# A change to a kernel

A Trainium2 kernel in raw Bass. Each change is traced through the code before it is run; then its result is given, and at the end why.

## The inputs

From the reference program:

~~~python
D_MODEL = 1024
BATCH = 1
SEQ = 256
DEPTH = 2
CTX_LEN = 256
GRID_W = 64
N_MIXERS = 2
N_HEADS = 8
HEAD_DIM = 64
V_DIM = 2 * HEAD_DIM
QK_WIDTH = N_HEADS * 2 * HEAD_DIM
V_WIDTH = N_HEADS * V_DIM
ROPE_THETA = 10000.0
ROPE_PAIRS = HEAD_DIM // 4
N_FOURIER_GROUPS = 4
FOURIER_GROUP = D_MODEL // N_FOURIER_GROUPS
D_FF = 2816
N_MOD = 9
Q_BLOCK = 128
EPS = 1e-6
N_ATTN_LAYERS = (DEPTH + N_MIXERS - 1) // N_MIXERS
N_FOURIER_LAYERS = DEPTH // N_MIXERS
DEPTH_2 = 1
CHUNK = 64
SB_BLOCK = 128
SB_HEADS = 8
SB_HEAD_DIM = 64
SB_WIDTH = SB_HEADS * SB_HEAD_DIM
RET_HEADS = 8
RET_QK_DIM = 64
RET_V_DIM = 128
RET_QK_WIDTH = RET_HEADS * RET_QK_DIM
RET_V_WIDTH = RET_HEADS * RET_V_DIM
IN_COLS = 3 * SB_WIDTH + 2 * RET_QK_WIDTH + 2 * RET_V_WIDTH
N_BRANCHES = 2
ROPE_BASE = 10000.0
N_GROUPS = 4
EXPERTS_PER_GROUP = 4
N_EXPERTS = N_GROUPS * EXPERTS_PER_GROUP
TOP_K_IN_GROUP = 2
D_FF_EXPERT = 512
_drawn_inputs = setup_inputs
def setup_inputs(seed=0):
    out = dict(first_inputs(seed))
    for name, value in second_inputs(seed + 1).items():
        if name != "x":
            out[name + "_2"] = value
    return out
def setup_inputs(seed=0):
    import zlib
    import numpy as np
    out = dict(_drawn_inputs(seed))
    spreads = {}
    factors = {'attn_q_g': 3.68,
     'attn_k_g': 4.026,
     'attn_lam_q1': 3.816,
     'attn_lam_k1': 5.071,
     'attn_lam_q2': 3.929,
     'attn_lam_k2': 8.0,
     'norm_mix_g_2': 2.679,
     'b_gate_2': 6.304,
     'ret_norm_g_2': 5.062,
     'norm_ffn_g_2': 3.184,
     'b_group_router_2': 4.149,
     'b_expert_router_2': 4.061,
     'norm_final_g_2': 2.841}
    for name, (base, spread) in spreads.items():
        noise = np.random.default_rng([zlib.crc32(name.encode()), seed]).standard_normal(out[name].shape)
        drawn = base * np.exp(spread * noise) if base else spread * noise
        out[name] = __import__('jax').numpy.asarray(drawn.astype(out[name].dtype))
    for name, factor in factors.items():
        out[name] = (out[name] * factor).astype(out[name].dtype)
    return out
~~~

## The kernel

This version passes the check below. Parts that the changes do not touch are left out, as marked.

~~~python
from contextlib import ExitStack
import numpy as np
import concourse.bass as bass
from concourse import mybir
F32 = mybir.dt.float32
F32R = mybir.dt.float32r
ALU = mybir.AluOpType
ACT = mybir.ActivationFunctionType
AX_X = mybir.AxisListType.X
P = 128
D = 1024
KD = D // P
SEQ = 256
CTX = 256
BOTH = SEQ + CTX
# ... lines 16 to 19 left out
U = 4
HEADS = 8
LAM_INIT = 0.2
THIRDS = (8, 8, 6)
# ... lines 24 to 32 stand in the diff
DEC_W = SEQ + P
CONST = {}
_at = 0
for _name, _n in (("ident", P), ("ones", P), ("blk64", P), ("rot16", P), ("rot32", P), ("after", P),
# ... lines 37 to 53 left out
        at, n = CONST[name]
# ... lines 55 to 66 left out
    before = (i[:, None] < i[None, :]).astype(np.float32)
# ... lines 68 to 98 left out
    for name, rounds, nk in stream():
# ... lines 100 to 102 left out
def stream():
    def ffn(name):
        for t, size in enumerate(THIRDS):
            yield f"{name}.up{t}", 2 * size // U, KD
            yield f"{name}.down{t}", KD // U, size
# ... lines 108 to 128 left out
def build(nc, t, out):
# ... lines 130 to 134 left out
    with ExitStack() as ctx:
        place = [((nc.sbuf_base + 63) // 64) * 64]
        def sb(name, width, dt=F32, parts=P, at=None):
            where = place[0] if at is None else at
            if at is None:
                place[0] += 32 * -(-width // 8)
                assert place[0] <= 229344 - 32, (name, place[0])
            return nc.alloc_sbuf_tensor_at(name, [parts, width], dt, offset=where)
        def sem(name):
            return ctx.enter_context(nc.semaphore(name))
        SLOT = KD * P
        raw = sb("raw", U * SLOT)
        hi_at = place[0]
# ... lines 148 to 150 left out
        nhi_at = place[0]
# ... lines 152 to 155 left out
        csil = sb("csil", 16)
# ... lines 157 to 163 left out
        rs = sb("rs", BOTH)
        rv_ = sb("rv_", BOTH)
        rstd = sb("rstd", BOTH)
        nt = sb("nt", 2 * BOTH)
        sg = sb("sg", 2 * BOTH)
        hf = sb("hf", 2 * BOTH)
# ... lines 170 to 180 stand in the diff
                self.at = start
            def __call__(self, name, width, dt=F32, parts=P):
                x = sb(name, width, dt, parts, at=self.at)
                self.at += 32 * -(-width // 8)
                assert self.at <= 229344 - 32, (name, self.at)
                return x
        A = At(region)
# ... lines 188 to 207 left out
        A = At(region)
# ... lines 209 to 211 left out
        A = At(region)
# ... lines 213 to 217 left out
        rvt = A("rvt", 2 * D)
        rg = A("rg", KD * SEQ)
        gates = A("gates", 16 * SEQ)
        wz = A("wz", 5 * 2 * DEC_W)
# ... lines 222 to 228 stand in the diff
        wr = A("wr", KD * 20)
        rbias = A("rbias", 20)
        lg = A("lg", 2 * 20)
        tiny = A("tiny", 2 * 64)
        cmbT = A("cmbT", SEQ, parts=N_EXPERTS)
        yt_out = sb("yt_out", 2 * D, at=region)
        ps = ctx.enter_context(nc.psum_tensor("ps", [P, 8 * 512], F32))
        def bank(b, n=512, first=0, parts=slice(0, P)):
            return ps[parts, 512 * b + first:512 * b + first + n]
        modps = bank(7).rearrange("p (b c) -> p b c", c=2)
        landed = [sem(f"landed{u}") for u in range(U)]
        hi_ready = sem("hi_ready")
        lo_ready = sem("lo_ready")
        slab_done = sem("slab_done")
        evacuated = sem("evacuated")
        sg_ready = sem("sg_ready")
        hhi_ready = sem("hhi_ready")
        hlo_ready = sem("hlo_ready")
# ... lines 247 to 253 stand in the diff
        sq_ready = sem("sq_ready")
        sq_used = sem("sq_used")
        var_ready = sem("var_ready")
        rstd_ready = sem("rstd_ready")
        nt_ready = sem("nt_ready")
        nhi_ready = sem("nhi_ready")
        nlo_ready = sem("nlo_ready")
        in_x = sem("in_x")
        in_vec = sem("in_vec")
        in_const = sem("in_const")
        vec_turned = sem("vec_turned")
        cols_ready = sem("cols_ready")
        csil_ready = sem("csil_ready")
        eps_ready = sem("eps_ready")
        dve_link = sem("dve_link")
        act_link = sem("act_link")
        out_done = sem("out_done")
        x_rows_turned = sem("x_rows_turned")
        x_turned = sem("x_turned")
        fin_turned = sem("fin_turned")
        fin_copied = sem("fin_copied")
# ... lines 275 to 293 left out
        def const(name, cols_=None):
            at, n = CONST[name]
            return cst[:, at:at + (n if cols_ is None else cols_)]
# ... lines 297 to 306 left out
        def run(eng, rounds, body, peel_first=False):
            first = 0
            if peel_first and rounds > 1:
                body(0, False)
                first = 1
            if rounds - 1 - first >= 2:
                with eng.Fori(first, rounds - 1) as i:
                    body(i, False)
            else:
                for i in range(first, rounds - 1):
                    body(i, False)
            body(rounds - 1, True)
        NORMS = ["l0n0", "l0n1", "l0n2", "l1n0", "l1n1", "l1n2", "mix", "ffn", "final"]
        S = {}
        def stage_sem(name):
            if name not in S:
                S[name] = sem(name)
# ... lines 324 to 336 left out
        block = ctx.enter_context(nc.Block())
        @block.sync
# ... lines 339 to 363 stand in the diff
                    r0, rounds, _ = ph[f"{name}.up{th}"]
                    cuts = MOD_CUTS[th] if mods else (0, rounds)
                    for i0, i1 in zip(cuts, cuts[1:]):
                        def up(i):
# ... lines 368 to 397 stand in the diff
                sp.dma_start(lamv[:, 64 * i:64 * i + 64], t[name][0:1, :].to_broadcast([P, 64])).then_inc(S["in_lam"], 16)
            plain("v", w, 2 * KD)
            plain("wo", t["attn_w_o"][0], 0)
            ffn("l0f2", t["ffn2_w_gu"][0], t["ffn2_w_d"][0])
            ffn("l1f1", t["ffn1_w_gu"][1], t["ffn1_w_d"][1])
            plain("fourier", t["fourier_w"][0], 0)
            sp.wait_ge(evacuated, 4 * ph["fourier"][0])
            sp.dma_start(dft[:, :], t["dft"]).then_inc(S["in_dft"], 16)
# ... lines 406 to 411 left out
            for h in range(HEADS):
                if h < 2:
                    sp.wait_ge(evacuated, 4 * ph["sbq"][0])
                else:
                    sp.wait_ge(S["rw_done"], h - 1)
                sp.dma_start(decay[:, (h % 2) * DEC_W:(h % 2 + 1) * DEC_W], t["decay"][:, h * DEC_W:(h + 1) * DEC_W]).then_inc(S[f"in_dec{h % 2}"], 16)
            plain("retout", t["w_ret_out_2"][0], 0)
            plain("wout", t["w_out_2"][0], 0)
            sp.wait_ge(S["mix_lo"], KD)
            sp.dma_start(wr[:, :].rearrange("p (k n) -> p k n", k=KD)[:, :, 0:4], k128(t["w_group_router_2"][0])).then_inc(S["in_router"], 16)
            sp.dma_start(wr[:, :].rearrange("p (k n) -> p k n", k=KD)[:, :, 4:20], k128(t["w_expert_router_2"][0])).then_inc(S["in_router"], 16)
            sp.dma_start(rbias[:, 0:4], t["b_group_router_2"][0:1, :].to_broadcast([P, 4])).then_inc(S["in_rbias"], 16)
            sp.dma_start(rbias[:, 4:20], t["b_expert_router_2"][0:1, :].to_broadcast([P, 16])).then_inc(S["in_rbias"], 16)
            sp.dma_start(sel[:, :], t["expert_rows"]).then_inc(S["in_sel"], 16)
            r0 = ph["moe"][0]
            with sp.Fori(0, N_EXPERTS) as e:
                for i in range(2):
                    for u in range(U):
                        w = t["w_exp_up_2"] if u % 2 else t["w_exp_gate_2"]
                        src = w.rearrange("l e (k p) n -> p (l e) k n", p=P)[:, bass.ds(e, 1), :, (2 * i + u // 2) * P:(2 * i + u // 2 + 1) * P]
                        slab(4 * e + (r0 + i), u, KD, src.rearrange("p a k n -> p (a k) n"))
                for i in range(2):
                    for u in range(U):
                        c = U * i + u
                        src = t["w_exp_down_2"].rearrange("l e (k p) n -> p (l e) k n", p=P)[:, bass.ds(e, 1), :, c * P:(c + 1) * P]
                        slab(4 * e + (r0 + 2 + i), u, 4, src.rearrange("p a k n -> p (a k) n"))
            sp.wait_ge(fin_copied, KD)
            for h in range(2):
                sp.dma_start(out[0, h * P:(h + 1) * P, :], yt_out[:, h * D:(h + 1) * D]).then_inc(out_done, 16)
            sp.wait_ge(out_done, 32)
        @block.scalar
        def _(act):
# ... lines 444 to 448 left out
            def split_hi(r, u, nk, wait_done=True):
                act.wait_ge(landed[u], 16 * r + 16)
                if wait_done:
                    act.wait_ge(slab_done, U * (r - 1) + u + 1)
                nc.scalar.activation(hi[:, u * SLOT:u * SLOT + nk * P], raw[:, u * SLOT:u * SLOT + nk * P], ACT.Copy).then_inc(hi_ready, 1)
            def plain(name, side=None, squares=None):
                r0, rounds, nk = ph[name]
                def body(i, last):
                    for u in range(U):
# ... lines 458 to 461 left out
                        n_k = next_nk(name) if last else nk
# ... lines 463 to 471 left out
            def hidden_pair(r, p, T, j, split0, split1):
                act.wait_ge(slab_done, U * r + 2 * p + 2)
                nc.scalar.activation(sg[:, p * BOTH:p * BOTH + T], bank(2 * p, T), ACT.Silu).then_inc(sg_ready, 1)
                split0()
                act.wait_ge(evacuated, U * r + 2 * p + 2)
                nc.scalar.activation(chunk(hhi, j, part=tok(T)), hf[:, p * BOTH:p * BOTH + T], ACT.Copy).then_inc(hhi_ready, 1)
                split1()
            def ffn(name, T, squares=None):
                for th, size in enumerate(THIRDS):
                    key = f"{name}.up{th}"
                    r0, rounds, nk = ph[key]
                    def up(i, last):
                        n_k = next_nk(key) if last else nk
                        for p in range(2):
                            hidden_pair(i + r0, p, T, 2 * i + p, lambda: split_hi(i + (r0 + 1), 2 * p, n_k),
                                        lambda: split_hi(i + (r0 + 1), 2 * p + 1, n_k))
                    run(act, rounds, up)
                    plain(f"{name}.down{th}", squares=squares if th == len(THIRDS) - 1 else None)
# ... lines 490 to 493 left out
                    act.wait_ge(sq_used, KD * s + k - 1)
                nc.scalar.activation(sq[:, (k % 2) * BOTH:(k % 2) * BOTH + T], chunk(xs, k, part=tok(T)), ACT.Square).then_inc(sq_ready, 1)
# ... lines 496 to 503 stand in the diff
                        nc.scalar.activation(full[:, k * SEQ:(k + 1) * SEQ], src, ACT.Identity, bias=shift(k)[0]).then_inc(S["xf_ready"], 1)
                    halves = list(zip(shift(k), (T - SEQ, 0)))
                    for b, at in halves:
                        ins = nc.scalar.activation(chunk(nhi, k, part=slice(BOTH - T + at, BOTH - T + at + SEQ)), src[:, at:at + SEQ], ACT.Identity, bias=b)
                    ins.then_inc(nhi_ready, 1)
            def norm(s, T, shift, full=None):
                norm_root(s, T)
                norm_hi(s, T, shift, full)
            def mod_shift(sets, s):
                return lambda k: [modc[:, 72 * c + 24 * s + k:72 * c + 24 * s + k + 1] for c in sets]
# ... lines 514 to 517 left out
            for name, src in rows:
                n = src.shape[0] * src.shape[1] // P
                act.dma_start(vrow[VEC[name]:VEC[name] + n, 0:P], src.rearrange("a (k p) -> (a k) p", p=P)).then_inc(in_vec, 16)
            for half in range(2):
                for name, src in (("q_g", t["attn_q_g"]), ("k_g", t["attn_k_g"])):
                    act.dma_start(vrow[VEC[name]:VEC[name] + 1, 64 * half:64 * half + 64], src).then_inc(in_vec, 16)
            act.dma_start(vrow[VEC["sub_g"]:VEC["sub_g"] + 1, 0:P], t["attn_sub_g"]).then_inc(in_vec, 16)
# ... lines 525 to 533 stand in the diff
            nc.scalar.activation(rootc[:, :], epsc[:, :], ACT.Sqrt)
# ... lines 535 to 545 stand in the diff
            plain("q")
            plain("v")
# ... lines 548 to 556 left out
            for h in range(HEADS):
# ... lines 558 to 566 left out
                for b in range(2):
                    nc.scalar.activation(aT[:, 512 * b:512 * b + 512], bank(b), ACT.Copy).then_inc(S["at_copied"], 1)
# ... lines 569 to 573 left out
            nc.scalar.activation(x_half(nhi), oT[:, :].rearrange("p (k n) -> p k n", k=KD), ACT.Copy).then_inc(S["on_hi"], 1)
# ... lines 575 to 580 left out
            for i in range(8):
                act.wait_ge(S["y_done"], i + 1)
                nc.scalar.activation(yt[:, 512 * i:512 * i + 512], bank(i % 4), ACT.Copy).then_inc(S["y_copied"], 1)
            for c in range(KD):
                act.wait_ge(S["f_done"], c + 1)
                nc.scalar.activation(chunk(nhi, c, part=X_COLS), bank(4 + c % 4, SEQ), ACT.Copy).then_inc(S["f_hi"], 1)
# ... lines 587 to 595 left out
            for c in range(4):
# ... lines 597 to 606 left out
                nc.scalar.activation(chunk(nhi, c, part=slice(0, SEQ)), bank(2 * (c % 2), SEQ), ACT.Copy).then_inc(S["sb_hi"], 1)
# ... lines 608 to 612 left out
            for h in range(HEADS):
                act.wait_ge(S["mix_full"], h + 1)
                nc.scalar.activation(chunk(nhi, h, part=X_COLS), yr[:, h * SEQ:(h + 1) * SEQ], ACT.Copy).then_inc(S["ro_hi"], 1)
            plain("sbout")
            plain("retout")
            for c in range(KD):
                act.wait_ge(S["gate_raw"], c + 1)
                nc.scalar.activation(chunk(nhi, c, part=X_COLS), gates[:, c * SEQ:(c + 1) * SEQ], ACT.Copy).then_inc(S["mix_hi"], 1)
# ... lines 621 to 627 left out
            for b in range(N_EXPERTS // 2):
                act.wait_ge(S["cmb_ps"], 2 * b + 2)
                nc.scalar.activation(cmb[:, 512 * b:512 * b + 512], bank(4 + b % 4), ACT.Copy).then_inc(S["cmb_done"], 1)
            r0 = ph["moe"][0]
            def expert(e, last):
                for i in range(2):
                    n_k = KD if i == 0 else 4
# ... lines 635 to 646 left out
        def _(dve):
# ... lines 648 to 653 left out
            def split_lo(r, u, nk):
                dve.wait_ge(hi_ready, U * r + u + 1)
                s = slice(u * SLOT, u * SLOT + nk * P)
                v.tensor_tensor(lo[:, s], raw[:, s], hi[:, s].bitcast(F32), ALU.subtract).then_inc(lo_ready, 1)
            def plain(name, evac, mods=False, side=None):
# ... lines 659 to 671 stand in the diff
                    for i in range(rounds):
                        body(i, i == rounds - 1)
                else:
                    run(dve, rounds, body)
            def rows_pairs(name, evac, side=None):
                r0, rounds, nk = ph[name]
                for i in range(rounds):
                    for p in range(2):
                        dve.wait_ge(slab_done, U * (r0 + i) + 2 * p + 2)
                        evac(p, 2 * i + p)
                        for u in (2 * p, 2 * p + 1):
# ... lines 683 to 703 stand in the diff
                up = bank(2 * p + 1, T)
                if not (isinstance(h, int) and h < 2):
                    dve.wait_ge(hlo_ready, h - 1)
                if weigh is not None:
                    dve.wait_ge(slab_done, U * r + 2 * p + 2)
                    v.tensor_tensor(f, up, weigh, ALU.mult).then_inc(S["cu_ready"], 1)
                    up = f
                    dve.wait_ge(S["cu_ready"], h + 1 - moe_h0)
                dve.wait_ge(sg_ready, h + 1)
                v.tensor_tensor(f, sg[:, p * BOTH:p * BOTH + T], up, ALU.mult).then_inc(evacuated, 2)
                split0()
                dve.wait_ge(hhi_ready, h + 1)
                v.tensor_tensor(chunk(hlo, j, part=tok(T)), f, chunk(hhi, j, part=tok(T)).bitcast(F32), ALU.subtract).then_inc(hlo_ready, 1)
# ... lines 717 to 746 stand in the diff
                    for i, (col_, at) in enumerate(zip(g, (T - SEQ, 0))):
                        x = chunk(xs, c, part=slice(BOTH - T + at, BOTH - T + at + SEQ))
                        ins = v.scalar_tensor_tensor(out=x, in0=bank(u, SEQ, at), scalar=col_, in1=x, op0=ALU.mult, op1=ALU.add)
                    ins.then_inc(evacuated, 1)
                return evac
            def gates_of(sets, s):
                return lambda c: [gcol[:, bass.ds(24 * k + 8 * s + c, 1)] for k in sets]
            def norm_var(s, T):
                dve.wait_ge(sq_used, KD * s + KD)
                v.tensor_scalar(rs[:, 0:T], bank(4, T), 1.0 / D, EPS, ALU.mult, ALU.add).then_inc(var_ready, 1)
                dve.wait_ge(var_ready, 2 * s + 1)
                v.reciprocal(rv_[:, 0:T], rs[:, 0:T]).then_inc(var_ready, 1)
            def norm_apply(s, T, gain, shift):
# ... lines 760 to 779 left out
            def mod_gain(sets, s):
                return lambda k: [acol[:, 24 * c + 8 * s + k:24 * c + 8 * s + k + 1] for c in sets]
            def mod_shift(sets, s):
                return lambda k: [modc[:, 72 * c + 24 * s + k:72 * c + 24 * s + k + 1] for c in sets]
# ... lines 784 to 787 left out
            def take_mod(sets, l, b0, b1, last=True):
                for i, (k, cond) in enumerate(sets):
                    ins = v.tensor_tensor(modc[:, 72 * k + b0:72 * k + b1], modps[:, 72 * l + b0:72 * l + b1, cond],
                                          cols[:, B_MOD + 72 * l + b0:B_MOD + 72 * l + b1], ALU.add)
                    if i == len(sets) - 1:
                        ins.then_inc(mod_copied, 1)
                    else:
                        link(ins)
            def gain_cols(sets, l, s):
                for k, _ in sets:
                    link(v.scalar_tensor_tensor(out=acol[:, 24 * k + 8 * s:24 * k + 8 * s + 8],
                                                in0=modc[:, 72 * k + 24 * s + 8:72 * k + 24 * s + 16], scalar=1.0,
                                                in1=cols[:, VEC["norm_g"] + 24 * l + 8 * s:VEC["norm_g"] + 24 * l + 8 * s + 8],
                                                op0=ALU.add, op1=ALU.mult))
            def gate_cols(sets, s):
                for k, _ in sets:
# ... lines 804 to 824 stand in the diff
            v.tensor_copy(cols[:, :], bank(6, N_COLS)).then_inc(cols_ready, 1)
            for i in range(8):
                dve.wait_ge(x_rows_turned, i + 1)
                half, tc = i % 2, i // 2
# ... lines 829 to 853 stand in the diff
                return evac
            plain("k", keep(lambda c: qk[:, bass.ds(c * QKW + SEQ, BOTH)], BOTH))
            plain("q", keep(lambda c: qk[:, bass.ds(c * QKW, SEQ)], SEQ))
            def keep_v(p, c):
                for h in range(2):
                    dst = vv[:, 2 * h * D:2 * (h + 1) * D].rearrange("p (t n) -> p t n", t=2)[:, :, c * 2 * P:(c + 1) * 2 * P]
# ... lines 860 to 868 left out
            for i, name in enumerate(("q_g", "k_g")):
                v.tensor_scalar(rotg[:, i * P:(i + 1) * P], const("rot16"), col(name), None, ALU.mult).then_inc(S["rotg_ready"], 1)
            for h in range(HEADS):
# ... lines 872 to 875 left out
                v.tensor_scalar(tq[:, :], ps[:, 6 * 512 + SEQ:8 * 512], 1.0 / 64, EPS, ALU.mult, ALU.add).then_inc(S["qk_var"], 1)
# ... lines 877 to 895 left out
            for h in range(HEADS):
# ... lines 897 to 899 left out
                for q in range(2):
# ... lines 901 to 903 left out
                    v.scalar_tensor_tensor(out=e0, in0=e1, scalar=rsum2[:, 2 * q + 1:2 * q + 2], in1=e0, op0=ALU.mult, op1=ALU.add).then_inc(S["a_done"], 1)
# ... lines 905 to 1049 left out
            def expert(e, last):
                for i in range(2):
                    n_k = KD if i == 0 else 4
# ... lines 1053 to 1075 left out
        def _(pe):
# ... lines 1077 to 1112 left out
            def rounds_of(i0, i1, body):
                if i1 - i0 > 1:
                    with pe.Fori(i0, i1) as i:
                        body(i)
                elif i1 > i0:
                    body(i0)
            def plain(name, T=SEQ, xh=nhi, xl=nlo, part=None, squares=None, chunk_ready=None, side=None):
                r0, rounds, nk = ph[name]
# ... lines 1121 to 1132 left out
                elif chunk_ready:
                    body(0, True)
# ... lines 1135 to 1163 stand in the diff
                for th, size in enumerate(THIRDS):
                    r0, rounds, nk = ph[f"{name}.up{th}"]
                    def up(i, lowest=0, first=False):
                        for u in range(U):
# ... lines 1168 to 1196 stand in the diff
            def normed(s):
                return lambda k: pe.wait_ge(nlo_ready, KD * s + k + 1)
            pe.wait_ge(in_vec, 16 * N_VEC_DMAS)
            pe.wait_ge(in_const, 16)
            pe.transpose(bank(6, N_VEC), vrow[0:N_VEC, 0:P], const("ident")[0:N_VEC, 0:N_VEC])
# ... lines 1202 to 1205 left out
            pe.wait_ge(in_x, 64)
            for i in range(8):
# ... lines 1208 to 1210 left out
                for k in range(4):
                    at = tc * D + (4 * half + k) * P
                    ins = pe.transpose(bank(i % 4, P, k * P), xraw[:, at:at + P], const("ident"))
# ... lines 1214 to 1222 stand in the diff
            rows_pairs("v", BOTH)
            pe.wait_ge(S["rotg_ready"], 2)
# ... lines 1225 to 1415 left out
~~~

## The check

Each version is built for the chip and then run in the instruction-level simulator with its race detector on. The run must end, and the outputs must be finite and agree with the reference within bounds. A version can fail by a data race, a semaphore race, a deadlock, NaN or inf, wrong values, a read of memory that it has not written, or a refusal by the build. The simulator fills memory that was never written with NaN and refuses most reads of bytes that still belong to an earlier tile. The race detector takes semaphore waits and drains, with what follows from them, as order. Queue order serves between TensorE's matmuls and transposes, except in the row-tile case below; on another engine it does not order a compute instruction's write after an earlier compute instruction's read, whatever the distance. It also counts as data races, when nothing orders them, two engines on one PSUM bank and 32-partition quadrant, reads included; two matmuls from different row tiles of one tiling mode into one bank and quadrant; and two Pool instructions in which different Q7 cores both read or both write the same 16 partitions, the cores being counted from each operand's start partition. A wait on an engine's compute instruction covers its earlier compute instructions. Most reads of SBUF or PSUM bytes last written under another tensor's name are refused, padding included.

## Change 1, to the kernel above

~~~diff
--- before.py
+++ after.py
@@ -24,9 +24,11 @@
 FFN_ROUNDS = sum(2 * t // U for t in THIRDS) + len(THIRDS) * KD // U
 MOD_W = 256
 MOD_UNITS = N_MOD * D // MOD_W
-MOD_FIRST = 2 * D // MOD_W
-MOD_ROUNDS = (2 * MOD_UNITS - MOD_FIRST) // U
-MOD_PE = 3
+MOD_NEED = 2 * D // MOD_W
+MOD_FIRST = 3 * D // MOD_W
+MOD_BOTH = 2 * D // MOD_W
+MOD_JOBS = 2 * MOD_UNITS - MOD_FIRST + MOD_BOTH
+MOD_LAG = 3
 N_EXPERTS = 16
 EXP_FF = 512
 BIG = 1e30
@@ -170,11 +172,16 @@
         region = place[0]
         hhi = sb("hhi", KD * BOTH, F32R)
         hlo = sb("hlo", KD * BOTH, F32R)
+        modw_at = place[0]
         modw = sb("modw", 2 * KD * MOD_W)
         macc = sb("macc", U * MOD_W)
+        mrow = sb("mrow", 2 * MOD_W, parts=2)
         end_ffn = place[0]
         xraw = sb("xraw", 4 * D, at=region + 4 * KD * BOTH)
-        mod_early = [sb(f"mod_early{m}", KD * MOD_W, at=(hi_at if m < 4 else nhi_at) + 4 * KD * MOD_W * (m % 4)) for m in range(MOD_FIRST)]
+        MOD_BYTES = 4 * KD * MOD_W
+        early_at = [hi_at + MOD_BYTES * m for m in range(4)] + [nhi_at + MOD_BYTES * m for m in range(4)]
+        early_at += [modw_at, modw_at + MOD_BYTES, region + 4 * KD * BOTH, region + 4 * KD * BOTH + MOD_BYTES]
+        mod_early = [sb(f"mod_early{m}", KD * MOD_W, at=early_at[m]) for m in range(MOD_FIRST)]
         vrow = sb("vrow", 3 * P, at=region)
         class At:
             def __init__(self, start):
@@ -222,7 +229,7 @@
         decay = A("decay", 2 * DEC_W)
         yr = sb("yr", HEADS * SEQ, at=region)
         rvar = sb("rvar", HEADS * SEQ, at=region + 4 * (8 * SEQ + D))
-        A = At(end_ffn - 4 * (2 * KD * MOD_W + U * MOD_W))
+        A = At(modw_at)
         xr = A("xr", KD * SEQ)
         cmb = A("cmb", N_EXPERTS * SEQ)
         sel = A("sel", N_EXPERTS * P, parts=N_EXPERTS)
@@ -247,7 +254,8 @@
         mod_landed = [sem(f"mod_landed{s}") for s in range(2)]
         mod_early_landed = [sem(f"mod_early_landed{m}") for m in range(MOD_FIRST)]
         mod_first_done = sem("mod_first_done")
-        mod_pe_done = sem("mod_pe_done")
+        mod_rows = sem("mod_rows")
+        mod_rows_copied = sem("mod_rows_copied")
         mod_chain = sem("mod_chain")
         mod_summed = sem("mod_summed")
         mod_copied = sem("mod_copied")
@@ -339,25 +347,38 @@
         def _(sp):
             def mod_unit(l, m, dst, landed_):
                 sp.dma_start(dst.rearrange("p (k n) -> p k n", k=KD), k128(t["w_mod"][l])[:, :, bass.ds(m * MOD_W, MOD_W)]).then_inc(landed_, 16)
-            for m in range(MOD_FIRST):
+            for i, src in enumerate((t["ctx"], t["x"])):
+                for h in range(2):
+                    sp.dma_start(xraw[:, (2 * i + h) * D:(2 * i + h + 1) * D], src[0, h * P:(h + 1) * P, :]).then_inc(in_x, 16)
+            for m in range(MOD_NEED):
                 mod_unit(0, m, mod_early[m][:, :], mod_early_landed[m])
             def slab(r, u, nk, src, first=False):
                 if not first:
                     sp.wait_ge(lo_ready, U * (r - 1) + u + 1)
                 sp.dma_start(raw[:, u * SLOT:u * SLOT + nk * P].rearrange("p (k n) -> p k n", k=nk), src).then_inc(landed[u], 16)
-            def mod_beside(r, u, lowest):
-                n = U * r + u
-                pe = U * MOD_PE
-                if U * lowest + u < pe + 2:
-                    if U * lowest + u >= 2:
-                        sp.wait_ge(mod_pe_done, n - 1)
-                else:
-                    sp.wait_ge(mod_chain, 8 * n - 8 * (pe + 1))
-                l = 0 if MOD_FIRST + U * lowest < MOD_UNITS else 1
-                mod_unit(l, n + (MOD_FIRST - l * MOD_UNITS), modw[:, (u % 2) * KD * MOD_W:(u % 2 + 1) * KD * MOD_W], mod_landed[u % 2])
+            def mod_load(q):
+                if isinstance(q, int) and q < 0:
+                    return
+                if isinstance(q, int) and q < MOD_BOTH:
+                    if q == 0:
+                        sp.wait_ge(mod_first_done, MOD_NEED + 2)
+                    elif q >= 2:
+                        sp.wait_ge(mod_chain, 2 * KD * (q - 1))
+                    mod_unit(0, MOD_FIRST + q, modw[:, (q % 2) * KD * MOD_W:(q % 2 + 1) * KD * MOD_W], mod_landed[q % 2])
+                    return
+                for s in range(2):
+                    sp.wait_ge(mod_chain, 2 * KD * q + KD * (s - 1))
+                    m = 2 * q + (MOD_FIRST - MOD_BOTH + s)
+                    if q_layer[0]:
+                        m = 2 * q + (MOD_FIRST - MOD_BOTH + s - MOD_UNITS)
+                    mod_unit(q_layer[0], m, modw[:, s * KD * MOD_W:(s + 1) * KD * MOD_W], mod_landed[s])
+            q_layer = [0]
             def cols_of(w, c):
                 return k128(w)[:, :, bass.ds(c * P, P)]
-            MOD_CUTS = ((0, 1, 2, 4), (0, 2, 4), (0, 3))
+            MOD_CUTS = ((0, 1, 2, 3, 4), (0, 3, 4), (0, 3))
+            def mods_beside(r, p, lowest):
+                q_layer[0] = 1 if 2 * (2 * lowest + p - 3) + MOD_FIRST - MOD_BOTH >= MOD_UNITS else 0
+                mod_load(2 * r + (p - 3))
             def ffn(name, w_gu, w_d, mods=False):
                 at = 0
                 for th, size in enumerate(THIRDS):
@@ -368,30 +389,37 @@
                             for u in range(U):
                                 slab(i + r0, u, KD, cols_of(w_gu, 2 * i + (at + u // 2 + (D_FF // P if u % 2 else 0))),
                                      first=r0 + i1 == 1)
-                                if mods and r0 + i0 > 0:
-                                    mod_beside(i + (r0 - 1), u, r0 + i0 - 1)
+                                if mods and u % 2:
+                                    mods_beside(i + r0, u // 2, r0 + i0)
                         if i1 - i0 > 1:
                             with sp.Fori(i0, i1) as i:
                                 up(i)
                         else:
                             up(i0)
+                        if mods and r0 + i0 == 0:
+                            for m in range(MOD_NEED, MOD_FIRST):
+                                if m == MOD_NEED + 2:
+                                    sp.wait_ge(x_rows_turned, 8)
+                                mod_unit(0, m, mod_early[m][:, :], mod_early_landed[m])
                     r0, rounds, _ = ph[f"{name}.down{th}"]
                     for i in range(rounds):
                         for u in range(U):
                             c = U * i + u
                             slab(r0 + i, u, size, k128(w_d[at * P:(at + size) * P, :])[:, :, c * P:(c + 1) * P])
-                            if mods and r0 + i - 1 < MOD_ROUNDS:
-                                mod_beside(r0 + i - 1, u, r0 + i - 1)
+                            if mods and u % 2:
+                                mods_beside(r0 + i, u // 2, r0 + i)
                     at += size
             ffn("l0f1", t["ffn1_w_gu"][0], t["ffn1_w_d"][0], mods=True)
-            def plain(name, w, c0, nk=KD):
+            def plain(name, w, c0, nk=KD, mods=False):
                 r0, rounds, _ = ph[name]
                 for i in range(rounds):
                     for u in range(U):
                         c = c0 + U * i + u
                         slab(r0 + i, u, nk, k128(w)[:, :, c * P:(c + 1) * P])
+                        if mods and u % 2 and 2 * (2 * (r0 + i) + u // 2 - 3) < MOD_JOBS:
+                            mods_beside(r0 + i, u // 2, r0 + i)
             w = t["attn_w_qkv"][0]
-            plain("k", w, KD)
+            plain("k", w, KD, mods=True)
             plain("q", w, 0)
             sp.wait_ge(evacuated, 4 * ph["k"][0])
             for i, name in enumerate(("attn_lam_q1", "attn_lam_k1", "attn_lam_q2", "attn_lam_k2")):
@@ -496,8 +524,10 @@
             def norm_root(s, T):
                 act.wait_ge(var_ready, 2 * s + 2)
                 nc.scalar.activation(rstd[:, 0:T], rv_[:, 0:T], ACT.Sqrt).then_inc(rstd_ready, 1)
-            def norm_hi(s, T, shift, full=None):
+            def norm_hi(s, T, shift, full=None, between=None):
                 for k in range(KD):
+                    if between:
+                        between(k)
                     act.wait_ge(nt_ready, KD * s + k + 1)
                     src = nt[:, (k % 2) * BOTH:(k % 2) * BOTH + T]
                     if full is not None:
@@ -525,9 +555,6 @@
             for l in range(2):
                 act.dma_start(vrow[0:72, (1 + l) * P:(2 + l) * P], t["b_mod"][l, :].rearrange("(k p) -> k p", p=P)).then_inc(in_vec, 16)
             act.dma_start(cst[:, :], t["consts"]).then_inc(in_const, 16)
-            for i, src in enumerate((t["ctx"], t["x"])):
-                for h in range(2):
-                    act.dma_start(xraw[:, (2 * i + h) * D:(2 * i + h + 1) * D], src[0, h * P:(h + 1) * P, :]).then_inc(in_x, 16)
             act.wait_ge(cols_ready, 1)
             nc.scalar.activation(csil[:, :], cols[:, 0:16], ACT.Silu).then_inc(csil_ready, 1)
             act.wait_ge(eps_ready, 1)
@@ -535,11 +562,21 @@
             act.wait_ge(x_turned, 8)
             for k in range(KD):
                 square(0, BOTH, k, 0)
-            norm_root(0, BOTH)
-            act.wait_ge(mod_first_done, MOD_FIRST)
-            for u in range(U):
-                split_hi(0, u, KD, wait_done=False)
-            norm_hi(0, BOTH, mod_shift((0, 1), 0))
+            def mod_row_copy(m):
+                act.wait_ge(mod_rows, m + 1)
+                if m >= 2:
+                    act.wait_ge(mod_first_done, m - 1)
+                nc.scalar.activation(mrow[:, (m % 2) * MOD_W:(m % 2 + 1) * MOD_W], bank(5 + m % 2, MOD_W, parts=slice(0, 2)), ACT.Copy).then_inc(mod_rows_copied, 1)
+            for m in range(MOD_NEED):
+                mod_row_copy(m)
+                if m == 1:
+                    norm_root(0, BOTH)
+                if m == 5:
+                    act.wait_ge(mod_first_done, 4)
+                if m >= 5:
+                    split_hi(0, m - 5, KD, wait_done=False)
+            split_hi(0, 3, KD, wait_done=False)
+            norm_hi(0, BOTH, mod_shift((0, 1), 0), between=lambda k: mod_row_copy(MOD_NEED + k // 2) if k % 2 == 0 else None)
             ffn("l0f1", BOTH, squares=(1, BOTH))
             norm(1, BOTH, mod_shift((0, 1), 1))
             plain("k")
@@ -659,13 +696,13 @@
                 r0, rounds, nk = ph[name]
                 def body(i, last):
                     for u in range(U):
+                        if mods:
+                            mod_job(i + r0, u, r0)
                         dve.wait_ge(slab_done, U * i + (U * r0 + u + 1))
                         evac(u, U * i + u)
                         n_k = next_nk(name) if last else nk
                         if n_k:
                             split_lo(i + (r0 + 1), u, n_k)
-                        if mods and r0 + i < MOD_ROUNDS:
-                            mod_beside(i + r0, u, r0)
                         if side:
                             side(U * i + u)
                 if mods or side:
@@ -683,21 +720,27 @@
                             split_lo(i + (r0 + 1), u, nk if i < rounds - 1 else next_nk(name))
                         if side:
                             side(2 * i + p)
-            def mod_beside(r, u, lowest):
-                n = U * r + u
-                dve.wait_ge(mod_landed[u % 2], 8 * (n - u % 2) + 16)
-                if lowest > MOD_PE:
-                    dve.wait_ge(mod_summed, n - (U * MOD_PE + 3))
-                w = modw[:, (u % 2) * KD * MOD_W:(u % 2 + 1) * KD * MOD_W]
+            def mod_job(r, u, lowest):
+                both = U * lowest < 2 * MOD_BOTH
+                slot = u // 2 if both else u % 2
+                cond = u % 2 if both else 0
+                if both:
+                    dve.wait_ge(mod_landed[slot], 16 * r + 16)
+                else:
+                    dve.wait_ge(mod_landed[slot], 32 * r + 16 * (u // 2 - (MOD_BOTH // 2 - 1)))
+                if lowest:
+                    dve.wait_ge(mod_summed, U * r + (u - (U - 1)))
+                w = modw[:, slot * KD * MOD_W:(slot + 1) * KD * MOD_W]
                 acc = macc[:, u * MOD_W:(u + 1) * MOD_W]
-                base = 8 * n - 8 * U * MOD_PE
+                base = KD * U * r + KD * u
                 for k in range(KD):
                     wk_ = w[:, k * MOD_W:(k + 1) * MOD_W]
+                    c = csil[:, KD * cond + k:KD * cond + k + 1]
                     if k == 0:
-                        ins = v.tensor_scalar(acc, wk_, csil[:, 0:1], None, ALU.mult)
+                        ins = v.tensor_scalar(acc, wk_, c, None, ALU.mult)
                     else:
                         dve.wait_ge(mod_chain, base + k)
-                        ins = v.scalar_tensor_tensor(out=acc, in0=wk_, scalar=csil[:, k:k + 1], in1=acc, op0=ALU.mult, op1=ALU.add)
+                        ins = v.scalar_tensor_tensor(out=acc, in0=wk_, scalar=c, in1=acc, op0=ALU.mult, op1=ALU.add)
                     ins.then_inc(mod_chain, 1)
             def hidden_pair(r, p, T, h, j, split0, split1, weigh=None):
                 f = hf[:, p * BOTH:p * BOTH + T]
@@ -717,30 +760,21 @@
                 split1()
             h_at = [0]
             moe_h0 = 4 * sum(THIRDS)
-            def ffn(name, T, gate, mods=None):
+            def ffn(name, T, gate, mods=False):
                 for th, size in enumerate(THIRDS):
                     key = f"{name}.up{th}"
                     r0, rounds, nk = ph[key]
-                    def up(i, last, with_mods=None):
+                    def up(i, last):
                         n_k = next_nk(key) if last else nk
                         for p in range(2):
-                            hidden_pair(i + r0, p, T, 2 * i + (h_at[0] + p), 2 * i + p, lambda: split_lo(i + (r0 + 1), 2 * p, n_k),
-                                        lambda: split_lo(i + (r0 + 1), 2 * p + 1, n_k))
-                            if with_mods is not None:
-                                for u in (2 * p, 2 * p + 1):
-                                    mod_beside(i + r0, u, with_mods)
-                    if mods is None:
-                        run(dve, rounds, up)
-                    elif th == 0:
-                        for i in range(MOD_PE):
-                            up(i, False)
-                        up(MOD_PE, True, MOD_PE)
-                    else:
-                        run(dve, rounds, lambda i, last: up(i, last, r0))
+                            def split(u):
+                                split_lo(i + (r0 + 1), u, n_k)
+                                if mods:
+                                    mod_job(i + r0, u, i if isinstance(i, int) and r0 == 0 else max(r0, 1))
+                            hidden_pair(i + r0, p, T, 2 * i + (h_at[0] + p), 2 * i + p, lambda: split(2 * p), lambda: split(2 * p + 1))
+                    run(dve, rounds, up, peel_first=mods and th == 0)
                     h_at[0] += size
-                    if mods is not None:
-                        mods(th)
-                    plain(f"{name}.down{th}", add_to_x(T, gate), mods=mods is not None)
+                    plain(f"{name}.down{th}", add_to_x(T, gate), mods=mods)
             def add_to_x(T, gate):
                 def evac(u, c):
                     g = gate(c)
@@ -804,21 +838,6 @@
                     link(v.tensor_scalar(gcol[:, 24 * k + 8 * s:24 * k + 8 * s + 8], modc[:, 72 * k + 24 * s + 16:72 * k + 24 * s + 24],
                                          1.0 if s == 1 else 0.5, None, ALU.mult))
             XC = ((0, 0), (1, 1))
-            def after_third(th):
-                if th == 0:
-                    dve.wait_ge(mod_pe_done, U * MOD_PE)
-                    dve.wait_ge(mod_summed, U * (4 - MOD_PE) - 1)
-                    take_mod(XC, 0, 16, 40)
-                    dve.wait_ge(mod_copied, 2)
-                    gate_cols(XC, 0)
-                    gain_cols(XC, 0, 1)
-                elif th == 1:
-                    dve.wait_ge(mod_summed, U * (10 - MOD_PE) - 1)
-                    take_mod(((0, 0),), 0, 40, 72)
-                    dve.wait_ge(mod_copied, 3)
-                    gate_cols(((0, 0),), 1)
-                    gain_cols(((0, 0),), 0, 2)
-                    gate_cols(((0, 0),), 2)
             link(v.memset(zcol[:, :], 0.0))
             v.memset(epsc[:, :], EPS).then_inc(eps_ready, 1)
             dve.wait_ge(vec_turned, 1)
@@ -829,25 +848,38 @@
                 dst = xs[:, :].rearrange("p (k n) -> p k n", k=KD)[:, 4 * half:4 * half + 4, tc * P:(tc + 1) * P]
                 v.tensor_copy(dst, bank(i % 4).rearrange("p (k n) -> p k n", k=4)).then_inc(x_turned, 1)
             norm_var(0, BOTH)
-            dve.wait_ge(mod_first_done, MOD_FIRST)
+            for u in range(U):
+                split_lo(0, u, KD)
+            dve.wait_ge(mod_first_done, MOD_NEED)
             dve.wait_ge(cols_ready, 1)
             take_mod(XC, 0, 0, 16)
             dve.wait_ge(mod_copied, 1)
             gain_cols(XC, 0, 0)
             norm_apply(0, BOTH, mod_gain((0, 1), 0), mod_shift((0, 1), 0))
-            for u in range(U):
-                split_lo(0, u, KD)
-            ffn("l0f1", BOTH, gates_of((0, 1), 0), mods=after_third)
-            dve.wait_ge(mod_summed, U * (MOD_ROUNDS - MOD_PE))
+            dve.wait_ge(mod_first_done, MOD_FIRST)
+            take_mod(XC, 0, 16, 24)
+            dve.wait_ge(mod_copied, 2)
+            gate_cols(XC, 0)
+            ffn("l0f1", BOTH, gates_of((0, 1), 0), mods=True)
+            norm_var(1, BOTH)
+            dve.wait_ge(mod_summed, MOD_JOBS)
+            take_mod(XC, 0, 24, 40)
+            dve.wait_ge(mod_copied, 3)
+            take_mod(((0, 0),), 0, 40, 72)
+            dve.wait_ge(mod_copied, 4)
+            gain_cols(XC, 0, 1)
+            norm_apply(1, BOTH, mod_gain((0, 1), 1), mod_shift((0, 1), 1))
+            gate_cols(((0, 0),), 1)
+            gain_cols(((0, 0),), 0, 2)
+            gate_cols(((0, 0),), 2)
             take_mod(((2, 0),), 1, 0, 72)
-            dve.wait_ge(mod_copied, 4)
+            dve.wait_ge(mod_copied, 5)
             for s in range(3):
                 gain_cols(((2, 0),), 1, s)
                 gate_cols(((2, 0),), s)
             def norm(s, T, gain, shift):
                 norm_var(s, T)
                 norm_apply(s, T, gain, shift)
-            norm(1, BOTH, mod_gain((0, 1), 1), mod_shift((0, 1), 1))
             def keep(dst_of, width):
                 def evac(u, c):
                     v.tensor_copy(dst_of(c), bank(u, width)).then_inc(evacuated, 1)
@@ -1135,29 +1167,36 @@
                     rounds_of(1, rounds, body)
                 else:
                     rounds_of(0, rounds, body)
-            def mod_whole(w, csrc, block):
+            def mod_first_rows(m):
+                pe.wait_ge(mod_early_landed[m], 16)
+                for k in range(KD):
+                    ins = pe.matmul(bank(5 + m % 2, MOD_W, parts=slice(0, 2)), csil[:, :].rearrange("p (c k) -> p k c", c=2)[:, k, :],
+                                    mod_early[m][:, k * MOD_W:(k + 1) * MOD_W], start=(k == 0), stop=(k == KD - 1))
+                ins.then_inc(mod_rows, 1)
+            def mod_first_turn(m):
+                pe.wait_ge(mod_rows_copied, m + 1)
+                if m == MOD_NEED:
+                    pe.wait_ge(mod_copied, 1)
                 for b in range(2):
-                    o = ps[:, bass.ds(4 * block + (7 * 512 + 2 * b), 2)]
-                    for k in range(KD):
-                        at = k * MOD_W + b * P
-                        ins = pe.matmul(o, w[:, at:at + P], csil[:, :].rearrange("p (c k) -> p k c", c=2)[:, k, :], start=(k == 0), stop=(k == KD - 1))
-                return ins
-            def mod_step(r, u, lowest, copied):
-                n = U * r + u
-                if lowest < MOD_PE:
-                    pe.wait_ge(mod_copied, copied)
-                    pe.wait_ge(mod_landed[u % 2], 8 * (n - u % 2) + 16)
-                    mod_whole(modw[:, (u % 2) * KD * MOD_W:(u % 2 + 1) * KD * MOD_W], csil, n + MOD_FIRST).then_inc(mod_pe_done, 1)
+                    at = (m % 2) * MOD_W + b * P
+                    ins = pe.matmul(bank(7, 2, 4 * m + 2 * b), mrow[:, at:at + P], const("ident", 2)[0:2, :], start=True, stop=True)
+                ins.then_inc(mod_first_done, 1)
+            def mod_sum(r, u, lowest):
+                n = U * lowest + u - MOD_LAG
+                if n < 0 or n >= MOD_JOBS:
                     return
-                if lowest == MOD_PE and u == 0:
-                    return
-                a = (u - 1) % U
-                pe.wait_ge(mod_copied, copied)
-                pe.wait_ge(mod_chain, 8 * n - 8 * U * MOD_PE)
+                a = (u - MOD_LAG) % U
+                if n == 0:
+                    pe.wait_ge(mod_copied, 2)
+                pe.wait_ge(mod_chain, KD * U * r + KD * (u - MOD_LAG + 1))
+                if n < 2 * MOD_BOTH:
+                    s = (u - MOD_LAG) % 2
+                    at = 2 * U * r + (2 * (u - MOD_LAG - s) + 4 * MOD_FIRST + s)
+                else:
+                    at = 4 * U * r + 4 * (u - MOD_LAG + MOD_FIRST - MOD_BOTH)
                 for b in range(2):
-                    at = a * MOD_W + b * P
-                    ins = pe.matmul(ps[:, bass.ds(4 * n + (7 * 512 + 4 * (MOD_FIRST - 1) + 2 * b), 1)], macc[:, at:at + P], const("ones", 1),
-                                    start=True, stop=True)
+                    w = macc[:, a * MOD_W + b * P:a * MOD_W + (b + 1) * P]
+                    ins = pe.matmul(ps[:, bass.ds(at + (7 * 512 + 2 * b), 1)], w, const("ones", 1), start=True, stop=True)
                 ins.then_inc(mod_summed, 1)
             h_at = [0]
             def ffn(name, T, norm, mods=False, squares=None):
@@ -1168,29 +1207,30 @@
                             ready_ = (lambda k: pe.wait_ge(nlo_ready, KD * norm + k + 1)) if first and u == 0 else None
                             slab(i + r0, u, nk, T, nhi, nlo, tok(T), isinstance(i, int) and r0 + i == 0, ready_)
                             if mods:
-                                mod_step(i + r0, u, lowest, (1, 2, 3)[th])
+                                mod_sum(i + r0, u, r0 + lowest)
                     if th == 0:
                         up(0, 0, True)
-                        if mods:
-                            rounds_of(1, MOD_PE, lambda i: up(i, 1))
-                            up(MOD_PE, MOD_PE)
-                        else:
-                            rounds_of(1, rounds, up)
+                        rounds_of(1, rounds, lambda i: up(i, 1))
+                    elif mods and th == 1:
+                        for i in range(rounds):
+                            up(i, i)
                     else:
-                        rounds_of(0, rounds, lambda i: up(i, r0))
+                        rounds_of(0, rounds, up)
                     r0, rounds, nk = ph[f"{name}.down{th}"]
                     for i in range(rounds):
                         for u in range(U):
                             c = U * i + u
                             ready_ = (lambda k: pe.wait_ge(hlo_ready, h_at[0] + k + 1)) if c == 0 else None
                             slab(r0 + i, u, nk, T, hhi, hlo, tok(T), chunk_ready=ready_)
-                            if mods and U * (r0 + i) + u <= U * MOD_ROUNDS:
-                                mod_step(r0 + i, u, r0 + i, (2, 3, 3)[th])
+                            if mods:
+                                mod_sum(r0 + i, u, r0 + i)
                             if squares and th == len(THIRDS) - 1 and c:
                                 norm_sum(squares[0], squares[1], c - 1)
                     h_at[0] += size
                 if squares:
                     norm_sum(squares[0], squares[1], KD - 1)
+                for u in range(MOD_LAG if mods else 0):
+                    mod_sum(FFN_ROUNDS, u, FFN_ROUNDS)
             def norm_sum(s, T, k):
                 pe.wait_ge(sq_ready, KD * s + k + 1)
                 pe.matmul(bank(4, T), const("ones"), sq[:, (k % 2) * BOTH:(k % 2) * BOTH + T], start=(k == 0), stop=(k == KD - 1)).then_inc(sq_used, 1)
@@ -1214,9 +1254,12 @@
                 ins.then_inc(x_rows_turned, 1)
             for k in range(KD):
                 norm_sum(0, BOTH, k)
-            for m in range(MOD_FIRST):
-                pe.wait_ge(mod_early_landed[m], 16)
-                mod_whole(mod_early[m], csil, m).then_inc(mod_first_done, 1)
+            for m0, m1 in ((0, MOD_NEED), (MOD_NEED, MOD_FIRST)):
+                mod_first_rows(m0)
+                for m in range(m0 + 1, m1):
+                    mod_first_rows(m)
+                    mod_first_turn(m - 1)
+                mod_first_turn(m1 - 1)
             ffn("l0f1", BOTH, 0, mods=True, squares=(1, BOTH))
             plain("k", BOTH, chunk_ready=normed(1))
             plain("q")
~~~

### Trace

1. Hunks in diff order.
 - Constants: `MOD_NEED` 8, `MOD_FIRST` 12, `MOD_BOTH` 8, `MOD_UNITS` 36, `MOD_JOBS` = 72-12+8 = 68, `MOD_LAG` 3.
 - SBUF: adds `mrow` (2 KiB), extends `mod_early` to 12 tiles, `A` starts at `modw_at`.
 - Semaphores: `mod_pe_done` goes; `mod_rows`, `mod_rows_copied` come.
 - SP: takes the x loads, then early units 0-7; `mod_load(q)` and `mods_beside` replace `mod_beside`; k phase carries loads.
 - ACT: loses the x loads; copies rows from banks 5/6 into `mrow`; `norm_hi` gains `between`.
 - DVE: `mod_job` replaces `mod_beside`, before the evacuation in `plain` and after each split in `ffn`; `after_third` goes; `take_mod` calls move.
 - PE: `mod_first_rows`, `mod_first_turn`, `mod_sum` into banks 5, 6, 7.

2. Job count. `FFN_ROUNDS` is (4+4+3)+6 = 17, so 68 slots, equal to `MOD_JOBS`. Jobs 0-15 are units 12-19 for two conditions; jobs 16-67 are the 52 units from 20 to 71 for one. The count agrees.

3. Do the early tiles clobber live data? Each tile is 8192 B. Tiles 0-1 span `hi` (16 KiB), 2-3 the next 16 KiB, 4-7 span the 32 KiB from `nhi_at`, 8-9 `modw`, 10-11 `hlo`/`xraw`. `hi` is first written at m == 5 after `act.wait_ge(mod_first_done, 4)`, so rows 0-3 are read. DVE `split_lo(0,u)` waits `hi_ready`, which carries that order. `nhi`/`nlo` are written after DVE's wait on `MOD_NEED`; ACT gets it through `nt_ready`. Tiles 10-11 wait `x_rows_turned` 8, so `xraw` is finished; DVE writes `hlo` only after `mod_first_done` 12. `modw` is refilled at q == 0 after `mod_first_done` 10, past tiles 8 and 9. No overlap is open.

4. Rows and turns on PE: rows(0), rows(1), turn(0), rows(2), turn(1), ... Does rows(2) overwrite bank 5 before ACT read it? turn(0) has waited `mod_rows_copied` 1, so no. Second group: rows(8) and rows(9) follow turn(7), which waited for 8 copies. ACT copy m into `mrow` slot m%2 waits `mod_first_done` m-1, so turn(m-2) is done. Bank 6 first held the vector transpose. The wait that protects `csil` and that read is not printed among the PE lines shown; `csil_ready` follows `cols_ready`, and the old matmuls needed `csil` too. Its line is left out.

5. Shapes. The row matmul has stationary `csil` [128,2], moving [128,256], output [2,256] in one bank. The turn has K=2, stationary `mrow` [2,128], moving `ident` [2,2], output [128,2] at column 4m+2b: block 2m+b, condition in the pair, matching `modps`. Each bank-7 result is one `start=True` matmul. The PSUM page says `first_mm` clears bits and not data, so older columns survive.

6. Does ACT's `between` make a cycle? Copies 8-11 fall at k = 0, 2, 4, 6. turn(8) needs copy 8 and `mod_copied` 1, which DVE raises before `norm_apply`. rows(10) needs tile 10, from SP after `x_rows_turned`. Copy 10 needs turn(8); copy 11 needs turn(9), which needs copy 9 (made at k = 2) . DVE's `norm_apply` needs only ACT's progress among the printed waits. PE reaches the first slab after turn(11), with copy 11 made at k = 6. No cycle shows. The interior of `norm_apply` is left out.

7. DVE start: `split_lo(0,u)` now precedes the mod wait. ACT's `split_hi` needs only PE turns and slabs landed; `norm_root` at m == 1 needs `norm_var(0)`, which DVE issues before the splits. It proceeds.

8. Loads against jobs. q is loaded at 2r+p-3. For q<8 the slot is q%2 and the wait is 16(q-1), the end of both jobs of q-2. For q≥8, slot s waits 16q+8(s-1): q=8 gives 120 and 128, covering jobs 14 and 15. Landed counts: both-jobs wait 16r+16; round 4, u=0 gives 128-48 = 80, that is four earlier loads plus one. Correct. At r=16, u=2: 512-32 = 480, 30 loads: 4 + (33-8+1) = 30. Correct. Two DMAs never share one slot semaphore in flight, since each load follows the previous consumer.

9. Layers and cuts. Layer 1 starts at q=16, which is r=9, p=1; `MOD_CUTS[1]` splits off round 3 (r=9), and lowest 9 gives 2·16+4 = 36, layer 1, while p=0 gives 34. Loop r=6-8 has q at most 14; loop r=12-14 has units up to 21. The k phase has q = 31, 32, 33 and stops as 68 < 68 is false. q=33 gives unit 35. In bounds.

10. Deadlock among SP, DVE, PE. Job(R,0) needs the load after slab(R+1,3), which waits for `split_lo(R,3)`, a round earlier. Job(R,2) needs the load after slab(R+2,1), needing `split_lo(R+1,1)`, issued at u=1 before it both in `ffn` and in `plain`. The load's chain wait covers jobs through 4R+1, also earlier. Job n needs `mod_summed` n-3, raised after slab n-1, whose operands were split a round before. PE after slab(r,3) waits for job 4r, which needs slabs 4r and 4r+1 only. Round 0, first sum: needs `mod_copied` 2, raised before DVE's `ffn`. The last rounds: loads for job 66 come after k's slab(18,1), which needs `split_lo(17,1)`, issued in down2's last round at u=1. The three tail sums have n = 65-67, waits 8(n+1). No cycle.

11. `mod_job` in loops: i=0 is peeled and lowest 0 skips the `macc` wait; Fori 1-2 and body 3 use lowest 1 and 3 and stay in the both branch; down0 has 16 < 16 false. The `macc` slot is n%4 on both engines. Chain waits are 8n+k, so each accumulate step is ordered after the last.

12. `mod_sum` columns: n=1 (r=1,u=0) has s=1, at = 8-8+48+1 = 49, unit 12 condition 1. n=16 gives 4·20 = 80. n=67 gives 4·71 = 284, inside the bank.

13. Bank 7 conflicts: `take_mod` 1 lies between `mod_first_done` 8 and turn(8)'s wait; take 2 between 12 and n==0's `mod_copied` 2; takes 3-5 after `mod_summed` 68. Blocks 16-24 come from units 8-11, 24-40 from units 12-19 with both conditions, 40-72 with condition 0 only. All blocks are written when read. `gate_cols(XC,0)` precedes its use in `add_to_x`; `gain_cols(XC,0,1)` precedes `norm_apply(1)`.

14. Removed waits: ACT's `mod_first_done` wait is replaced by the 4-wait and by `nt_ready`; DVE's `hf`/`hlo` guards still hold, as peeled i=0 keeps h = 0, 1 integers. Space: the region base is unchanged and `xr` keeps its address; growth is 2 KiB, with the total not formable.

15. Weighing: no fault found. The riskiest new access is the refill of `modw` over early tiles 8 and 9, closed by `sp.wait_ge(mod_first_done, MOD_NEED + 2)`; next is `hi` over tiles 0-1, closed by the wait for 4. Remaining doubt lies in lines left out. The forecast is a pass.

Verdict before the run: it passes the check (chance of passing: 85 in 100).

### Result

The version passed the check.

## Why change 1 passed

A near version failed with a data race:

~~~text
PsumBankConflict: PSUM bank conflict (core 0): PE WRITE(ps) and the earlier DVE READ(ps) both use PSUM bank 7, partitions 0-31, and nothing orders them: the earlier instruction is DVE instruction #19 and engine PE is only synchronized with DVE instructions through #13.
Prior Instruction I-4205 : DVE TensorTensor wait:S[dve_link]>=2 out=[dt.float32@modc_58_set+72:[[216, 128], [1, 16]]] in=[dt.float32@ps_set+3585:[[4096, 128], [2, 16]], dt.float32@cols_56_set+115:[[259, 128], [1, 16]]] op=AluOpType.add  update:S[mod_copied]++1
[cut]
~~~

From that version to this one:

~~~diff
--- before.py
+++ after.py
@@ -863,5 +863,5 @@
             ffn("l0f1", BOTH, gates_of((0, 1), 0), mods=True)
             norm_var(1, BOTH)
-            dve.wait_ge(mod_summed, MOD_UNITS - MOD_FIRST + MOD_BOTH)
+            dve.wait_ge(mod_summed, MOD_JOBS)
             take_mod(XC, 0, 24, 40)
             dve.wait_ge(mod_copied, 3)
@@ -873,5 +873,4 @@
             gain_cols(((0, 0),), 0, 2)
             gate_cols(((0, 0),), 2)
-            dve.wait_ge(mod_summed, MOD_JOBS)
             take_mod(((2, 0),), 1, 0, 72)
             dve.wait_ge(mod_copied, 5)
@@ -1177,4 +1176,6 @@
             def mod_first_turn(m):
                 pe.wait_ge(mod_rows_copied, m + 1)
+                if m == MOD_NEED:
+                    pe.wait_ge(mod_copied, 1)
                 for b in range(2):
                     at = (m % 2) * MOD_W + b * P
@@ -1186,4 +1187,6 @@
                     return
                 a = (u - MOD_LAG) % U
+                if n == 0:
+                    pe.wait_ge(mod_copied, 2)
                 pe.wait_ge(mod_chain, KD * U * r + KD * (u - MOD_LAG + 1))
                 if n < 2 * MOD_BOTH:
~~~

The place most easily broken is PSUM bank 7, which PE fills in stages while DVE reads it between them. DVE's first take reads blocks 0-15 after `mod_first_done` reaches 8. `mod_first_turn(8)` then writes the same bank. Its wait `mod_rows_copied` 9 gives no order against that read, because ACT makes copy 8 at k = 0, before any `nt_ready` wait.

`if m == MOD_NEED: pe.wait_ge(mod_copied, 1)` supplies the order. The near version lacks it. Its message names a DVE read at `ps_set+3585` (bank 7, condition 1) into `modc_58_set+72`, incrementing `mod_copied`: the second instruction of the first take. The PE write is not printed; it is likely turn 8.

`if n == 0: pe.wait_ge(mod_copied, 2)` states the order between the second take and the first job sum, but adds none: that sum also waits `mod_chain` 8, which DVE reaches in job 0, after the second take. In the other direction, the near version let DVE read at `mod_summed` 32. The layer-0 blocks were complete, and DVE was by then ordered after sum 65, through job 67's wait for `mod_summed` 64 and `norm_var(1)`'s wait for `sq_used` 16. The three tail sums, 66 to 68, could still be going into bank 7. Waiting for `MOD_JOBS` = 68 removes that overlap. This further hazard is not run separately.

The rule is the check's own: two engines on one bank and quadrant need order, reads included. The Trainium skill's PSUM page likewise guards by bank and quadrant, different addresses included.

On a chip. No chip run of this version is shown, and a pass in the simulator leaves that open.

The trace in hindsight. Step 13 decided it: it places the first take before turn(8)'s wait, the second before the n == 0 wait, and the last three after `mod_summed` 68. Step 15 ranks the `modw` refill as riskiest, though the near version broke at bank 7.

Recounted: 68 jobs, q = 16 at r = 9, landed 80 and 480, columns 49, 80 and 284 all hold.

Step 4 rested on a left-out PE wait for `csil`, step 6 on the left-out inside of `norm_apply`, and step 14 left the space total open. The pass settles these for the simulator and the build.

To carry over. When results for several stages share one PSUM bank and are read between stages, check at each hand-over that the writer waits for the last read and that the reader waits for every write issued so far, not only for the columns it takes.
